# A change to a kernel

A Trainium2 kernel in raw Bass. Each change is traced through the code before it is run; then its result is given, and at the end why.

## The inputs

From the reference program:

~~~python
D_MODEL = 1024
BATCH = 1
SEQ = 256
DEPTH = 2
N_MIXERS = 2
N_META = 16
GDN_HEADS = 8
GDN_HEAD_DIM = 128
GDN_WIDTH = GDN_HEADS * GDN_HEAD_DIM
GDN_CONV = 4
CHUNK = 64
META_PAD = (-N_META) % CHUNK
SC_WIDTH = D_MODEL
SC_CONV = 3
D_FF = 2816
FFN_CONV = 3
N_LAYERS_A = (DEPTH + 1) // 2
N_LAYERS_B = DEPTH // 2
ALPHA = (2.0 * DEPTH) ** 0.25
BETA_INIT = (8.0 * DEPTH) ** -0.25
LN_EPS = 1e-5
RMS_EPS = 1e-6
L2_EPS = 1e-6
Q_BLOCK = 128
P_DIM = 256
MLA_HEADS = 8
MLA_NOPE = 64
MLA_ROPE = 32
MLA_V = 64
Q_LORA = 256
KV_LORA = 256
ROPE_BASE = 10000.0
SB_HEADS = 8
SB_DIM = 64
FOX_HEADS = 16
FOX_DIM = 64
D_FF_2 = ((-(-8 * D_MODEL // 3)) + 255) // 256 * 256
DEEPNORM_ALPHA = (2.0 * DEPTH) ** 0.25
DEEPNORM_BETA = (8.0 * DEPTH) ** -0.25
N_EVEN = (DEPTH + 1) // 2
N_ODD = DEPTH // 2
IN_A = Q_LORA + KV_LORA + MLA_ROPE
IN_B = 3 * SB_HEADS * SB_DIM
IN_C = 3 * FOX_HEADS * FOX_DIM + FOX_HEADS
MIX_A = MLA_HEADS * MLA_V + SB_HEADS * SB_DIM
def setup_inputs(seed=0):
    out = dict(first_inputs(seed))
    for name, value in second_inputs(seed + 1).items():
        if name != "x":
            out[name + "_2"] = value
    return out
def setup_inputs(seed=0):
    import zlib
    import numpy as np
    out = dict(_drawn_inputs(seed))
    spreads = {}
    factors = {'a_norm': 8.0, 'a_q_norm_2': 8.0, 'a_kv_norm_2': 8.0, 'ple_b_gate_2': 8.0}
    for name, (base, spread) in spreads.items():
        noise = np.random.default_rng([zlib.crc32(name.encode()), seed]).standard_normal(out[name].shape)
        drawn = base * np.exp(spread * noise) if base else spread * noise
        out[name] = __import__('jax').numpy.asarray(drawn.astype(out[name].dtype))
    for name, factor in factors.items():
        out[name] = (out[name] * factor).astype(out[name].dtype)
    return out
~~~

## The kernel

This version passes the check below. Parts that the changes do not touch are left out, as marked.

~~~python
from contextlib import ExitStack
import numpy as np
import concourse.bass as bass
from concourse import mybir
F32 = mybir.dt.float32
F32R = mybir.dt.float32r
ALU = mybir.AluOpType
ACT = mybir.ActivationFunctionType
AX = mybir.AxisListType.X
P = 128
D = 1024
KT = D // P
SEQ, META = 256, 16
L = SEQ + META
FF = 2816
FT = FF // P
HEADS_A = 8
CH = 64
# ... lines 19 to 23 left out
RING = 4
# ... lines 25 to 30 left out
U = {}
NU = 0
for _n, _c in _SIZES:
    U[_n] = NU
# ... lines 35 to 41 left out
    PC[_n] = NPC
    NPC += _c
# ... lines 44 to 50 stand in the diff
        at[name] = n
        n += c
    return at, n
CA, NCA = _columns(_CONST_A)
CB, NCB = _columns(_CONST_B)
NEG = -1.0e30
DOWN_ORDER = [4, 5, 6, 7, 0, 1, 2, 3]
def build(nc, w, h0, par, ca, cb, pin, out):
    with ExitStack() as ctx:
        sems = {}
        def S(name):
            if name not in sems:
                sems[name] = ctx.enter_context(nc.semaphore(name))
            return sems[name]
        def sb(name, shape, dt=F32, where=ctx):
            return where.enter_context(nc.sbuf_tensor(name, shape, dt))
# ... lines 67 to 80 left out
        bank = [ctx.enter_context(nc.psum_tensor(f"bank{i}", [P, 512], F32)) for i in range(8)]
        acc, misc = bank[:4], bank[4:]
        def C(name, rows=slice(0, P), n=None):
            n = dict(_CONST_A)[name] if n is None else n
            return con[rows, CA[name]:CA[name] + n]
# ... lines 86 to 96 left out
        with ExitStack() as gdn:
# ... lines 98 to 101 left out
            X = sb("X", [P, NPAIR, HEADS_A, CH], where=gdn)
# ... lines 103 to 109 left out
            eg_last = sb("eg_last", [P, NCH, 8], where=gdn)
# ... lines 111 to 113 left out
        av = sb("av", [P, 2, N_MIX])
        con_b = sb("con_b", [P, NCB])
# ... lines 116 to 125 stand in the diff
            a_lo = sb("a_lo", [P, FT, N_FFN0], F32R, where=ffn)
        with ExitStack() as ple:
            pp = sb("pp", [P, KT, SEQ], where=ple)
        with ExitStack() as att:
            c_hi = sb("c_hi", [P, 4, SEQ], F32R, where=att)
            c_lo = sb("c_lo", [P, 4, SEQ], F32R, where=att)
# ... lines 132 to 147 stand in the diff
        block = ctx.enter_context(nc.Block())
        def halves(t):
            return [slice(0, 64)] if t == 0 else [slice(0, 64), slice(64, 128)]
        def rows_of(t):
            return slice(0, 64) if t == 0 else slice(0, P)
        PAIR_AT = [0, CH, 3 * CH]
        def proj_out(gate, j):
            pair = (acc[(gate + 2) % RING], acc[(gate + 3) % RING]) if j == 0 else (misc[2], misc[3])
# ... lines 156 to 165 left out
        def _(sp):
# ... lines 167 to 180 left out
            for m in range(KT):
                sp.wait_ge(S("ple_h"), KT + m + 1)
# ... lines 183 to 196 left out
        def at(t, j, cols=slice(None)):
            return t[:, j, cols] if isinstance(j, int) else t[:, bass.ds(j, 1), cols].rearrange("p a n -> p (a n)")
        @block.tensor
        def _(pe):
# ... lines 201 to 284 left out
            for t in range(NPAIR):
# ... lines 286 to 295 left out
                for hd in range(HEADS_A):
                    for n, rows in enumerate(halves(t)):
                        cols = slice(PAIR_AT[t] + 64 * n, PAIR_AT[t] + 64 * n + 64)
# ... lines 299 to 304 left out
                cols = slice(PAIR_AT[t], PAIR_AT[t] + P)
# ... lines 306 to 360 left out
            for c in range(NCH):
                t, rows, cols = chunk_of(c)
# ... lines 363 to 368 left out
            for c in range(NCH):
                t, rows, cols = chunk_of(c)
# ... lines 371 to 411 left out
            def tokens(u0, tiles, xh, xl, banks):
                n = tiles // 2
                for j in range(n):
# ... lines 415 to 417 left out
                    for i in range(2):
                        for kk in range(2):
                            k = 2 * j + kk
                            wc = slice(kk * 512, kk * 512 + 512)
                            tk = slice(i * P, i * P + P)
# ... lines 423 to 443 left out
            pe.wait_ge(S("acc_used"), U["m_sbv"])
            tokens(U["m_sbv"], KT, x_hi, x_lo, acc)
            pe.wait_ge(S("c_ready"), 4)
            pe.wait_ge(S("acc_used"), U["m_uq"])
# ... lines 448 to 453 left out
            def scores_mla(hd):
                o = misc[hd % 2]
                kq = (k_m[0:96, hd, :], q_m[0:96, hd, :])
                pe.matmul(o[:, 0:128], kq[1][:, 0:P], kq[0][:, 0:P], start=True, stop=True)
# ... lines 458 to 474 stand in the diff
                    pe.wait_ge(S("sm_probs"), g + 1)
                    if g >= 2:
                        pe.wait_ge(S("sm_turned_copied"), g - 1)
                    o = misc[2 + hd % 2]
                    for j in range(3):
                        mm = pe.transpose(o[:, j * P:j * P + P], prob[:, g % 2, j * P:j * P + P], C("ident"))
                    mm.then_inc(S("sm_turned"), 1)
                def times_v(hd):
                    g = base + hd
                    pe.wait_ge(S("sm_turned_copied"), g + 1)
                    rows = slice(64 * (hd % 2), 64 * (hd % 2) + 64)
                    ob = acc[(hd // 2) % 4]
# ... lines 487 to 494 stand in the diff
                for hd in range(n + 1):
                    if hd + 2 < n:
                        score(hd + 2)
                    if hd < n:
                        turn(hd)
                    if hd >= 1:
                        times_v(hd - 1)
            o_base = [0]
            pe.wait_ge(S("acc_used"), U["m_out"])
            pe.wait_ge(S("con_b_in"), 16)
# ... lines 505 to 553 stand in the diff
                panels(up, 2 * FT, SEQ, True)
                down(dn, SEQ)
                def project(j):
                    if j == 0:
                        pe.wait_ge(S("p_split"), 1)
                        pe.wait_ge(S("acc_used"), proj)
# ... lines 560 to 565 left out
            panels(U["f_qk"], 16, SEQ)
# ... lines 567 to 577 stand in the diff
            panels(U["f_out"], 8, SEQ, True)
# ... lines 579 to 581 left out
        def _(act):
            A = nc.scalar.activation
            def split(u, s):
# ... lines 585 to 590 left out
                A(w_hi[:, slot, :], raw[:, slot, :], ACT.Copy).then_inc(S("hi_ready"), 1)
            def ahead(u, s):
                split(u + RING, s + RING)
            x_sets = [0]
            def layer_norm(n, N):
# ... lines 596 to 600 left out
                A(std[:, 0, 0:N], misc[1][:, 0:N], ACT.Sqrt, bias=eps[:, 0:1], scale=1.0 / D).then_inc(S("ln_std"), 1)
                for k in range(KT):
                    act.wait_ge(S("ln_scaled"), KT * n + k + 1)
                    A(x_hi[:, k, 0:N], r[:, k, 0:N], ACT.Identity, bias=par_col(f"ln_b{n}", k)).then_inc(S("x_hi"), 1)
# ... lines 605 to 610 left out
            for k in range(4):
                act.wait_ge(S(f"h0_in{k // 2}"), 16)
                A(x_hi[:, 2 * k:2 * k + 2, :], h[:, 2 * k:2 * k + 2, :], ACT.Copy).then_inc(S("x_hi"), 1)
# ... lines 614 to 634 left out
            tk = lambda i: tok[:, i, :, :]
# ... lines 636 to 682 left out
            for c in range(NCH):
                t, rows, cols = chunk_of(c)
# ... lines 685 to 715 left out
            def up_phase(u0, N, conv):
                base = ups[0] * FT
                cbase = sum(up_conv[:ups[0]]) * FT
                def pair(u, s, j):
# ... lines 720 to 723 left out
                    if conv is not None:
                        A(cv[:, par, 0:N - 2], acc[g][:, 0:N - 2], ACT.Copy, scale=par_col(conv, j * 3)).then_inc(S("ffn_tap0"), 1)
# ... lines 726 to 735 left out
                    A(at(a_hi, j, slice(0, M)), av[:, par, 0:M], ACT.Copy).then_inc(S("a_hi"), 1)
# ... lines 737 to 745 left out
            def b_tile(u, s, j):
                act.wait_ge(S("unit_done"), u + 1)
                act.wait_ge(S("b_cx"), j)
                A(av[:, 0, 0:N_FFN0], acc[s % RING][:, 0:N_FFN0], ACT.Copy).then_inc(S("b_c"), 1)
# ... lines 750 to 758 left out
            for k in range(4):
                A(x_hi[:, 2 * k:2 * k + 2, 0:N_B], r[:, 2 * k:2 * k + 2, 0:N_B], ACT.Copy).then_inc(S("x_hi"), 1)
            x_hi_n[0] += 4
            out_phase(U["b_out"], 8)
            layer_norm(2, N_B)
# ... lines 764 to 769 stand in the diff
                u = U["m_in"] + j
# ... lines 771 to 774 left out
            for j in range(2):
                act.wait_ge(S("c_sum"), j + 1)
                A(std[:, j, 0:SEQ], misc[j][:, 0:SEQ], ACT.Sqrt, bias=eps[:, 1:2], scale=1.0 / 256).then_inc(S("c_std"), 1)
            for j in range(4):
                act.wait_ge(S("c_normed"), j + 1)
                A(c_hi[:, j, :], r[:, 4 + j, 0:SEQ], ACT.Copy).then_inc(S("c_hi"), 1)
            act.wait_ge(S("acc_used"), U["m_sbqk"])
# ... lines 782 to 789 stand in the diff
                act.wait_ge(S("unit_done"), u + 1)
                ahead(u, u)
            A(v_s[:, 0, :], acc[0][:, :], ACT.Copy).then_inc(S("acc_used"), 2)
            A(v_s[:, 1, :], acc[1][:, :], ACT.Copy).then_inc(S("acc_used"), 2)
            for j in range(2):
                u = U["m_uq"] + j
                act.wait_ge(S("unit_done"), u + 1)
                for m in range(4):
                    A(q_m[0:64, 4 * j + m, :], (acc, misc)[j][m][0:64, 0:SEQ], ACT.Copy).then_inc(S("q_nope"), 1)
# ... lines 799 to 804 left out
            a.then_inc(S("acc_used"), 1)
# ... lines 806 to 809 left out
            A(v_m[:, 1, :], misc[1][:, :], ACT.Copy).then_inc(S("acc_used"), 1)
            ahead(u, u)
            def softmax_heads(n, base, ob):
                for hd in range(n):
                    g = base + hd
                    act.wait_ge(S("sm_max"), g + 1)
# ... lines 816 to 823 stand in the diff
                after(base + n - 1, n - 1, ob)
                o_high(n // 2 - 1, ob, pv(base + n))
            def after(g, hd, ob):
                act.wait_ge(S("sm_turned"), g + 1)
                if g >= 2:
                    act.wait_ge(S("pv_done"), pv(g - 1))
                A(probT[:, g % 2, :], misc[2 + hd % 2][:, 0:384], ACT.Copy).then_inc(S("sm_turned_copied"), 1)
                if hd % 2 and hd >= 3:
                    o_high(hd // 2 - 1, ob, pv(g - 1))
            def pv(g):
                return g if g <= 8 else g + 8
            def o_high(m, ob, pvs):
# ... lines 836 to 873 stand in the diff
                for j in range(2):
                    u = proj + j
                    act.wait_ge(S("unit_done"), u + 1)
                    if i == 1 and j == 0:
                        act.wait_ge(S("ple_h"), KT)
                    for m in range(4):
                        a = A(pp[:, 4 * j + m, :], proj_out(gate, j)[m], ACT.Copy)
                    a.then_inc(S("acc_used"), 1)
                    ahead(u, u)
                for m in range(KT):
                    u = gate + m
                    act.wait_ge(S("unit_done"), u + 1)
                    if m >= 2:
                        act.wait_ge(S("ple_h"), KT * i + m - 1)
                    A(sl[:, m % 2, 0:SEQ], acc[u % RING][:, 0:SEQ], ACT.Sigmoid, bias=par_col(f"ple_b{i}", m)).then_inc(S("acc_used"), 1)
                    ahead(u, u)
            ffn_and_ple(0, 5, U["up2"], U["down2"], U["proj0"], U["gate0"])
            act.wait_ge(S("ple_h"), KT)
            act.wait_ge(S("unit_done"), U["gate0"] + 8)
            for k in range(4):
                A(x_hi[:, 2 * k:2 * k + 2, 0:SEQ], h[:, 2 * k:2 * k + 2, 0:SEQ], ACT.Copy).then_inc(S("x_hi"), 1)
# ... lines 895 to 897 left out
            A(fl[0:16, 0, :], acc[u % RING][0:16, 0:SEQ], ACT.Identity, bias=prm[0:16, PC["b_f"]:PC["b_f"] + 1]).then_inc(S("acc_used"), 1)
            ahead(u, u)
# ... lines 900 to 907 stand in the diff
            act.wait_ge(S("f_act"), 1)
            A(fl[0:16, 1, :], fl[0:16, 1, :], ACT.Exp, scale=-1.0).then_inc(S("f_act"), 1)
# ... lines 910 to 923 stand in the diff
            layer_norm(6, SEQ)
            ffn_and_ple(1, 7, U["up3"], U["down3"], U["proj1"], U["gate1"])
        @block.vector
        def _(dve):
# ... lines 928 to 930 left out
            def split(u, s):
# ... lines 932 to 935 left out
                V.tensor_tensor(w_lo[:, slot, :], raw[:, slot, :], w_hi[:, slot, :].bitcast(F32), ALU.subtract).then_inc(S("lo_ready"), 1)
            def ahead(u, s):
                split(u + RING, s + RING)
# ... lines 939 to 944 left out
            def layer_norm(n, N):
                dve.wait_ge(S("ln_sum"), n + 1)
                mean = misc[0][:, 0:N].unsqueeze(1).to_broadcast([P, 2, N])
                for j in range(4):
                    t = r[:, 2 * j:2 * j + 2, 0:N]
                    V.scalar_tensor_tensor(out=t, in0=mean, scalar=-1.0 / D, in1=t, op0=ALU.mult, op1=ALU.add).then_inc(S("ln_centred"), 1)
# ... lines 951 to 953 left out
                for k in range(KT + 1):
# ... lines 955 to 957 left out
                    if k >= 1:
# ... lines 959 to 961 left out
                        V.scalar_tensor_tensor(out=x_lo[:, m, 0:N], in0=r[:, m, 0:N], scalar=par_col(f"ln_b{n}", m), in1=x_hi[:, m, 0:N].bitcast(F32), op0=ALU.add, op1=ALU.subtract).then_inc(S("x_ready"), 1)
# ... lines 963 to 974 left out
            dve.sem_inc(S("acc_used"), 1)
# ... lines 976 to 985 left out
                dve.sem_inc(S("acc_used"), 1)
# ... lines 987 to 989 left out
            tk = lambda i: tok[:, i, :, :]
# ... lines 991 to 1062 left out
            for lv in range(6):
                for t in range(NPAIR):
# ... lines 1065 to 1068 left out
                    mask = con[pr, CA["levels"] + lv * CH:CA["levels"] + lv * CH + CH].unsqueeze(1).to_broadcast([pr.stop, HEADS_A, CH])
# ... lines 1070 to 1110 left out
            for c in range(NCH):
                t, rows, cols = chunk_of(c)
# ... lines 1113 to 1116 left out
            for c in range(NCH):
                t, rows, cols = chunk_of(c)
# ... lines 1119 to 1166 left out
            def up_phase(u0, N, conv):
                base = ups[0] * FT
                cbase = sum(up_conv[:ups[0]]) * FT
                def pair(u, s, j):
# ... lines 1171 to 1185 left out
                    dve.sem_inc(S("acc_used"), 2)
# ... lines 1187 to 1212 left out
                dve.sem_inc(S("acc_used"), 3)
# ... lines 1214 to 1224 left out
            V.tensor_tensor(p_lo[:, :, :, :], p_raw[:, :, :, :], p_hi[:, :, :, :].bitcast(F32), ALU.subtract).then_inc(S("p_split"), 1)
            rope_rows, swap_rows = slice(64, 96), slice(96, 128)
            ropes = [0]
            def rope(dst, ps):
                n = ropes[0]
                a, b = rope_t[rope_rows, 0, :], rope_t[rope_rows, 1, :]
                V.tensor_tensor(a, ps[swap_rows, 0:SEQ], CBv("rope", swap_rows), ALU.mult)
                V.tensor_tensor(b, ps[rope_rows, 0:SEQ], CBv("rope", rope_rows), ALU.mult).then_inc(S("rope_parts"), 1)
# ... lines 1233 to 1235 left out
            dve.wait_ge(S("con_b_in"), 16)
            for j in range(5):
                u = U["m_in"] + j
                dve.wait_ge(S("unit_done"), u + 1)
                if j < 4:
                    dve.wait_ge(S("c_sq"), j + 1)
                    V.tensor_copy(r[:, j, 0:SEQ], acc[u % RING][:, 0:SEQ]).then_inc(S("acc_used"), 1)
                else:
                    rope(rope_t[rope_rows, 0, :], acc[u % RING]).then_inc(S("acc_used"), 1)
                    dve.wait_ge(S("acc_used"), u + 1)
                    V.tensor_copy(k_m[rope_rows, :, :], rope_t[rope_rows, 0, :].unsqueeze(1).to_broadcast([32, 8, SEQ])).then_inc(S("k_rope"), 1)
# ... lines 1247 to 1253 left out
                    V.scalar_tensor_tensor(out=r[:, 4 + 2 * j + m, 0:SEQ], in0=r[:, 2 * j + m, 0:SEQ], scalar=par_col("q_norm" if j == 0 else "kv_norm", m), in1=sd, op0=ALU.mult, op1=ALU.mult).then_inc(S("c_normed"), 1)
            for j in range(4):
# ... lines 1256 to 1263 stand in the diff
                for m in range(4):
                    a = rope(q_m[rope_rows, 4 * j + m, :], (acc, misc)[j][m])
# ... lines 1266 to 1268 left out
                dve.sem_inc(S("acc_used"), 1)
                dve.sem_inc(S("uq_read"), 1)
                ahead(u, u)
            ahead(U["m_ukn"], U["m_ukn"])
# ... lines 1273 to 1279 stand in the diff
                    if hd < n:
# ... lines 1281 to 1297 stand in the diff
                        V.reciprocal(stat[:, pb, 1, :], stat[:, pb, 1, :]).then_inc(S("sm_recip"), 1)
                        dve.wait_ge(S("sm_recip"), g + 1)
                        V.tensor_scalar(prob[:, pb, 0:128], prob[:, pb, 0:128], stat[:, pb, 1, 0:1], None, ALU.mult)
                        V.tensor_scalar(prob[:, pb, 128:384], prob[:, pb, 128:384], stat[:, pb, 1, 1:2], None, ALU.mult).then_inc(S("sm_probs"), 1)
                    if hd >= 5 and hd % 2 == 1:
                        o_low((hd - 5) // 2, ob)
                for m in (n // 2 - 2, n // 2 - 1):
                    o_low(m, ob)
            def o_low(m, ob):
# ... lines 1307 to 1331 stand in the diff
            residual(U["m_out"], SEQ, 0)
            layer_norm(4, SEQ)
            def ffn_and_ple(i, n, up, dn, proj, gate):
                up_phase(up, SEQ, None)
                down_phase(dn, SEQ, 0)
# ... lines 1337 to 1339 left out
                for m in range(KT):
                    u = gate + m
                    dve.wait_ge(S("acc_used"), u + 1)
                    g = sl[:, m % 2, 0:SEQ]
                    link(V.tensor_tensor(g, g, pp[:, m, :], ALU.mult))
                    V.tensor_tensor(h[:, m, 0:SEQ], h[:, m, 0:SEQ], g, ALU.add).then_inc(S("ple_h"), 1)
                    ahead(u, u)
                dve.wait_ge(S("ple_h"), KT * (i + 1))
            ffn_and_ple(0, 5, U["up2"], U["down2"], U["proj0"], U["gate0"])
# ... lines 1349 to 1355 stand in the diff
            link(V.tensor_tensor_scan(fl[0:16, 3, :], fl[0:16, 0, :], fl[0:16, 2, :], 0.0, ALU.mult, ALU.add))
# ... lines 1357 to 1364 stand in the diff
            layer_norm(6, SEQ)
            ffn_and_ple(1, 7, U["up3"], U["down3"], U["proj1"], U["gate1"])
        @block.gpsimd
        def _(pool):
            pool.sem_inc(S("a_ready"), 2)
            def layer_norm(n, N):
                for k in range(KT):
                    pool.wait_ge(S("ln_scaled"), KT * n + k + 1)
                    nc.gpsimd.tensor_scalar(h[:, k, 0:N], r[:, k, 0:N], par_col(f"ln_b{n}", k), None, ALU.add).then_inc(S("ln_h"), 1)
            def low_parts(n, N):
                with pool.Fori(0, FT // 2) as i:
                    for b in range(2):
                        j = i * 2 + b
                        pool.wait_ge(S("a_hi"), j + (n * FT + 1))
                        nc.gpsimd.tensor_tensor(at(a_lo, j, slice(0, N)), av[:, b, 0:N],
                                                at(a_hi, j, slice(0, N)).bitcast(F32), ALU.subtract).then_inc(S("a_ready"), 1)
            layer_norm(0, N_MIX)
            low_parts(0, N_FFN0)
            layer_norm(1, N_FFN0)
# ... lines 1384 to 1393 stand in the diff
    a = np.zeros((P, NCA), np.float32)
    def put(into, cols, name, value):
        into[:, cols[name]:cols[name] + value.shape[1]] = value
    full = np.arange(P)[None, :]
# ... lines 1398 to 1422 left out
    inv = (1.0 / (np.float32(10000.0) ** (np.arange(0, dim, 2, dtype=np.float32) / np.float32(dim)))).astype(np.float32)
    ang = np.arange(SEQ, dtype=np.float32)[None, :] * inv[:, None]
    cos, sin = np.cos(ang).astype(np.float32), np.sin(ang).astype(np.float32)
    rope = np.zeros((P, SEQ), np.float32)
# ... lines 1427 to 1436 stand in the diff
    def panel(u, m):
        t = np.zeros((D, P), np.float32)
        t[:, :m.shape[1]] = m
        w[u] = t.reshape(KT, P, P).transpose(1, 0, 2).reshape(P, D)
# ... lines 1441 to 1470 left out
    rope = np.zeros((D, P), np.float32)
# ... lines 1472 to 1493 left out
def _parameters(v):
    par = np.zeros((P, NPC), np.float32)
    def put(name, a):
        t = a.reshape(-1, P, a.shape[1]).transpose(1, 0, 2).reshape(P, -1)
        par[:, PC[name]:PC[name] + t.shape[1]] = t
# ... lines 1499 to 1537 left out
~~~

## The check

Each version is built for the chip and then run in the instruction-level simulator with its race detector on. The run must end, and the outputs must be finite and agree with the reference within bounds. A version can fail by a data race, a semaphore race, a deadlock, NaN or inf, wrong values, a read of memory that it has not written, or a refusal by the build. The simulator fills memory that was never written with NaN and refuses most reads of bytes that still belong to an earlier tile.

## Change 1, to the kernel above

~~~diff
--- before.py
+++ after.py
@@ -44,7 +44,7 @@
 _CONST_A = [("ident", P), ("ones", P), ("half_ones", P), ("half_tri", P), ("tri64", CH), ("eye64", CH), ("incl", CH),
             ("levels", 6 * CH), ("pair_up", CH), ("one_col", 31), ("live0", 1)]
 _CONST_B = [("mla_mask", 384), ("fox_mask", 384), ("sb_mask", 384), ("sb_past", 384), ("neg_tri", P), ("neg_ones", P),
-            ("rope", SEQ), ("sel", 16 * P)]
+            ("rope", SEQ), ("sel", 16)]
 def _columns(names):
     at, n = {}, 0
     for name, c in names:
@@ -116,10 +116,11 @@
         p_raw = sb("p_raw", [P, 2, 2, SEQ])
         p_hi = sb("p_hi", [P, 2, 2, SEQ], F32R)
         p_lo = sb("p_lo", [P, 2, 2, SEQ], F32R)
-        smx = sb("smx", [P, 2, 384])
+        smx = sb("smx", [P, 4, 384])
         prob = sb("prob", [P, 2, 384])
         probT = sb("probT", [P, 2, 384])
-        sb_log = sb("sb_log", [P, 2, 384])
+        sel_r = sb("sel_r", [P, 16 * P], F32R)
+        mask_r = sb("mask_r", [P, 2, P], F32R)
         stat = sb("stat", [P, 2, 3, 2])
         with ExitStack() as ffn:
             a_hi = sb("a_hi", [P, FT, N_FFN0], F32R, where=ffn)
@@ -132,16 +133,18 @@
             q_m = sb("q_m", [P, 8, SEQ], where=att)
             k_m = sb("k_m", [P, 8, SEQ], where=att)
             v_m = sb("v_m", [P, 2, 512], where=att)
-            q_s = sb("q_s", [P, 4, SEQ], where=att)
-            k_s = sb("k_s", [P, 4, SEQ], where=att)
+            k_s = sb("k_s", [P, 8, SEQ], F32R, where=att)
+            q_s = sb("q_s", [P, 8, SEQ], F32R, where=att)
+            q_sl = sb("q_sl", [P, 8, SEQ], F32R, where=att)
             v_s = sb("v_s", [P, 2, 512], where=att)
             rope_t = sb("rope_t", [P, 2, SEQ], where=att)
         with ExitStack() as fox:
-            q_f = sb("q_f", [P, 8, SEQ], where=fox)
-            k_f = sb("k_f", [P, 8, SEQ], where=fox)
+            q_f = sb("q_f", [P, 16, SEQ], F32R, where=fox)
+            k_f = sb("k_f", [P, 16, SEQ], F32R, where=fox)
+            k_fl = sb("k_fl", [P, 16, SEQ], F32R, where=fox)
             v_f = sb("v_f", [P, 2, 2, 512], where=fox)
-            fl = sb("fl", [P, 5, SEQ], where=fox)
-            dcum_col = sb("dcum_col", [P, 2, 16], where=fox)
+            dn = sb("dn", [P, SEQ], F32R, where=fox)
+        fl = r[:, 0:5, 0:SEQ]
         up_conv = [1, 1, 0, 0]
         def CBv(name, rows=slice(0, P)):
             return con_b[rows, CB[name]:CB[name] + dict(_CONST_B)[name]]
@@ -458,17 +461,17 @@
                 return pe.matmul(o[:, 128:384], kq[1][:, P:SEQ], kq[0][:, 0:SEQ], start=True, stop=True)
             def scores_fox(hd):
                 o = misc[hd % 2]
-                rows = slice(64 * (hd % 2), 64 * (hd % 2) + 64)
-                k, q = k_f[rows, hd // 2, :], q_f[rows, hd // 2, :]
-                sel = con_b[0:16, CB["sel"] + hd * P:CB["sel"] + hd * P + P]
-                pe.matmul(o[:, 0:128], q[:, 0:P], k[:, 0:P], start=True, stop=False)
-                pe.matmul(o[:, 0:128], sel, fl[0:16, 4, 0:P], start=False, stop=True)
-                pe.matmul(o[:, 128:384], q[:, P:SEQ], k[:, 0:SEQ], start=True, stop=False)
-                return pe.matmul(o[:, 128:384], sel, fl[0:16, 4, 0:SEQ], start=False, stop=True)
+                q, k, kl = q_f[:, hd, :], k_f[:, hd, :], k_fl[:, hd, :]
+                sel = sel_r[:, hd * P:hd * P + P]
+                for tk, cols, n in ((slice(0, P), slice(0, 128), P), (slice(P, SEQ), slice(128, 384), SEQ)):
+                    pe.matmul(o[:, cols], q[:, tk], k[:, 0:n], start=True, stop=False)
+                    pe.matmul(o[:, cols], q[:, tk], kl[:, 0:n], start=False, stop=False)
+                    mm = pe.matmul(o[:, cols], sel, dn[:, 0:n], start=False, stop=True)
+                return mm
             def softmax_heads(n, base, scores, v):
                 def score(hd):
                     if base + hd >= 2:
-                        pe.wait_ge(S("sm_masked"), base + hd - 1)
+                        pe.wait_ge(S("sm_max"), base + hd - 1)
                     scores(hd).then_inc(S("sm_scores"), 1)
                 def turn(hd):
                     g = base + hd
@@ -487,8 +490,7 @@
                     if hd % 2 == 0 and hd >= 8:
                         pe.wait_ge(S("o_split"), o_base[0] + hd // 2 - 3)
                     pT = probT[:, g % 2, :]
-                    pe.matmul(ob[rows, 0:128], v(0, hd), pT[:, 0:128], start=True, stop=True)
-                    pe.matmul(ob[rows, 128:256], v(0, hd), pT[:, 128:256], start=True, stop=False)
+                    pe.matmul(ob[rows, 0:256], v(0, hd), pT[:, 0:256], start=True, stop=False)
                     pe.matmul(ob[rows, 128:256], v(1, hd), pT[:, 256:384], start=False, stop=True).then_inc(S("pv_done"), 1)
                 score(0)
                 score(1)
@@ -505,49 +507,46 @@
             pe.wait_ge(S("m_ready"), 1)
             softmax_heads(8, 0, scores_mla, lambda i, hd: v_m[:, i, hd * 64:hd * 64 + 64])
             o_base[0] = 4
-            def sb_ops(hd):
-                rows = slice(64 * (hd % 2), 64 * (hd % 2) + 64)
-                return k_s[rows, hd // 2, :], q_s[rows, hd // 2, :]
             def sb_z(hd):
-                k, q = sb_ops(hd)
-                if hd >= 2:
-                    pe.wait_ge(S("sb_rem"), hd - 1)
-                else:
-                    pe.wait_ge(S("sm_masked"), 8)
-                o = misc[hd % 2]
-                pe.matmul(o[:, 0:256], k[:, 0:P], q[:, 0:SEQ], start=True, stop=True)
-                pe.matmul(o[:, 256:384], k[:, P:SEQ], q[:, P:SEQ], start=True, stop=True).then_inc(S("sb_logits"), 1)
-            def sb_sums(hd):
-                k, q = sb_ops(hd)
-                rem = prob[:, hd % 2, :]
-                pe.wait_ge(S("sb_rem"), hd + 1)
-                if hd >= 2:
-                    pe.wait_ge(S("sb_min"), hd - 1)
+                if hd >= 4:
+                    pe.wait_ge(S("sb_att"), hd - 3)
+                elif hd < 2:
+                    pe.wait_ge(S("sm_max"), 8)
                 else:
                     pe.wait_ge(S("sm_turned_copied"), 8)
-                o = misc[2 + hd % 2]
+                o = misc[hd]if hd < 4 else misc[hd - 4]
+                k, q, ql = k_s[:, hd, :], q_s[:, hd, :], q_sl[:, hd, :]
                 pe.matmul(o[:, 0:256], k[:, 0:P], q[:, 0:SEQ], start=True, stop=False)
-                pe.matmul(o[:, 0:256], CBv("neg_tri"), rem[:, 0:256], start=False, stop=False)
-                pe.matmul(o[:, 128:256], CBv("neg_ones"), rem[:, 256:384], start=False, stop=True)
-                pe.matmul(o[:, 256:384], k[:, P:SEQ], q[:, P:SEQ], start=True, stop=False)
-                pe.matmul(o[:, 256:384], CBv("neg_tri"), rem[:, 256:384], start=False, stop=True).then_inc(S("sb_sum"), 1)
-            sb_z(0)
-            sb_z(1)
-            for pair in range(4):
-                heads = (2 * pair, 2 * pair + 1)
-                for hd in heads:
+                pe.matmul(o[:, 0:256], k[:, 0:P], ql[:, 0:SEQ], start=False, stop=False)
+                pe.matmul(o[:, 0:128], mask_r[:, 1, :], mask_r[:, 0, :], start=False, stop=False)
+                pe.matmul(o[:, 256:384], k[:, P:SEQ], q[:, P:SEQ], start=False, stop=False)
+                pe.matmul(o[:, 256:384], k[:, P:SEQ], ql[:, P:SEQ], start=False, stop=False)
+                pe.matmul(o[:, 256:384], mask_r[:, 1, :], mask_r[:, 0, :], start=False, stop=True).then_inc(S("sb_logits"), 1)
+            def sb_sums(hd):
+                pe.wait_ge(S("sb_rem"), hd + 1)
+                o, rem = misc[hd % 4], prob[:, hd % 2, :]
+                pe.matmul(o[:, 0:256], CBv("neg_tri"), rem[:, 0:256], start=False, stop=False, skip_group_check=True)
+                pe.matmul(o[:, 128:256], CBv("neg_ones"), rem[:, 256:384], start=False, stop=False, skip_group_check=True)
+                pe.matmul(o[:, 256:384], CBv("neg_tri"), rem[:, 256:384], start=False, stop=True, skip_group_check=True).then_inc(S("sb_sum"), 1)
+            def sb_times_v(hd):
+                pe.wait_ge(S("sb_att"), hd + 1)
+                rows = slice(64 * (hd % 2), 64 * (hd % 2) + 64)
+                ob = acc[hd // 2]
+                if hd % 2 == 0:
+                    pe.wait_ge(S("o_split"), hd // 2 + 1)
+                weights = probT[:, hd % 2, :]
+                pe.matmul(ob[rows, 0:256], v_s[:, 0, hd * 64:hd * 64 + 64], weights[:, 0:256], start=True, stop=False)
+                pe.matmul(ob[rows, 128:256], v_s[:, 1, hd * 64:hd * 64 + 64], weights[:, 256:384], start=False, stop=True).then_inc(S("pv_done"), 1)
+            pe.wait_ge(S("mask_set"), 1)
+            for hd in range(3):
+                sb_z(hd)
+            for hd in range(9):
+                if hd < 8:
                     sb_sums(hd)
-                    if hd + 2 < 8:
-                        sb_z(hd + 2)
-                for hd in heads:
-                    pe.wait_ge(S("sb_att"), hd + 1)
-                    rows = slice(64 * (hd % 2), 64 * (hd % 2) + 64)
-                    ob = acc[pair]
-                    if hd % 2 == 0:
-                        pe.wait_ge(S("o_split"), pair + 1)
-                    weights = probT[:, hd % 2, :]
-                    pe.matmul(ob[rows, 0:256], v_s[:, 0, hd * 64:hd * 64 + 64], weights[:, 0:256], start=True, stop=False)
-                    pe.matmul(ob[rows, 128:256], v_s[:, 1, hd * 64:hd * 64 + 64], weights[:, 256:384], start=False, stop=True).then_inc(S("pv_done"), 1)
+                if hd >= 1:
+                    sb_times_v(hd - 1)
+                if hd + 3 < 8:
+                    sb_z(hd + 3)
             panels(U["m_out"], 8, SEQ, True)
             layer_norm(4, U["m_out"], SEQ, False)
             def ffn_and_ple(i, n, up, dn, proj, gate):
@@ -567,11 +566,8 @@
             for g in range(2):
                 pe.wait_ge(S("acc_used"), U["f_v"] + 4 * g)
                 tokens(U["f_v"] + 4 * g, KT, x_hi, x_lo, acc)
-            pe.wait_ge(S("dcum"), 1)
-            for i in range(2):
-                mm = pe.transpose(misc[0][:, i * 16:i * 16 + 16], fl[0:16, 3, i * P:i * P + P], C("ident", slice(0, 16), 16))
-            mm.then_inc(S("dcum_turned"), 1)
-            pe.wait_ge(S("dcum_copied"), 1)
+            pe.wait_ge(S("dn_ready"), 1)
+            pe.wait_ge(S("sel_set"), 1)
             pe.wait_ge(S("acc_used"), U["f_out"])
             o_base[0] = 8
             softmax_heads(16, 8, scores_fox, lambda i, hd: v_f[:, i, hd // 8, (hd % 8) * 64:(hd % 8) * 64 + 64])
@@ -764,6 +760,9 @@
             up_phase(U["up1"], N_B, "f_conv1")
             down_phase(U["down1"])
             layer_norm(3, SEQ)
+            act.wait_ge(S("con_b_in"), 16)
+            A(mask_r[:, 0, :], CBv("sb_mask")[:, 0:P], ACT.Copy)
+            A(mask_r[:, 1, :], C("ident"), ACT.Copy).then_inc(S("mask_set"), 1)
             act.wait_ge(S("p_in"), 16)
             A(p_hi[:, :, :, :], p_raw[:, :, :, :], ACT.Copy).then_inc(S("p_hi"), 1)
             for j in range(5):
@@ -782,8 +781,15 @@
             for j in range(8):
                 u = U["m_sbqk"] + j
                 act.wait_ge(S("unit_done"), u + 1)
-                dst = (q_s if j < 4 else k_s)[:, j % 4, :]
-                A(dst, acc[u % RING][:, 0:SEQ], ACT.Copy, scale=0.125 if j < 4 else 1.0).then_inc(S("acc_used"), 1)
+                o, g = acc[u % RING], 2 * (j % 4)
+                if j < 4:
+                    A(q_s[0:64, g, :], o[0:64, 0:SEQ], ACT.Copy, scale=0.125)
+                    A(q_s[64:128, g + 1, :], o[64:128, 0:SEQ], ACT.Copy, scale=0.125).then_inc(S("s_hi"), 1)
+                    A(q_s[64:128, g, :], o[0:64, 0:SEQ], ACT.Copy, scale=0.125)
+                    A(q_s[0:64, g + 1, :], o[64:128, 0:SEQ], ACT.Copy, scale=0.125).then_inc(S("s_read"), 1)
+                else:
+                    A(k_s[0:64, g, :], o[0:64, 0:SEQ], ACT.Copy)
+                    A(k_s[64:128, g + 1, :], o[64:128, 0:SEQ], ACT.Copy).then_inc(S("s_hi"), 1)
                 ahead(u, u)
             for j in range(4):
                 u = U["m_sbv"] + j
@@ -816,8 +822,8 @@
                     if g >= 2:
                         act.wait_ge(S("sm_turned"), g - 1)
                     pb = g % 2
-                    A(prob[:, pb, 0:128], smx[:, pb, 0:128], ACT.Exp, bias=stat[:, pb, 0, 0:1], accum_out=stat[:, pb, 1, 0:1])
-                    A(prob[:, pb, 128:384], smx[:, pb, 128:384], ACT.Exp, bias=stat[:, pb, 0, 1:2],
+                    A(prob[:, pb, 0:128], smx[:, pb, 0:128], ACT.Exp, bias=stat[:, pb, 0, 0:1], scale=-1.0, accum_out=stat[:, pb, 1, 0:1])
+                    A(prob[:, pb, 128:384], smx[:, pb, 128:384], ACT.Exp, bias=stat[:, pb, 0, 1:2], scale=-1.0,
                       accum_out=stat[:, pb, 1, 1:2]).then_inc(S("sm_exp"), 1)
                     if hd >= 1:
                         after(g - 1, hd - 1, ob)
@@ -836,38 +842,37 @@
                 act.wait_ge(S("pv_done"), pvs)
                 A(x_hi[:, ob + m, 0:SEQ], acc[m % 4][:, 0:SEQ], ACT.Copy).then_inc(S("x_hi"), 1)
             softmax_heads(8, 0, 0)
-            def sb_exp(hd):
-                pb = hd % 2
+            act.preload_act_table_set("natural_log_exp_and_others")
+            def sb_soft(hd):
+                z = smx[:, hd % 4, :]
                 act.wait_ge(S("sb_logits"), hd + 1)
-                A(smx[:, pb, :], misc[pb][:, 0:384], ACT.Abs).then_inc(S("sb_abs"), 1)
+                if hd >= 4:
+                    act.wait_ge(S("sb_rem"), hd - 3)
+                A(z, misc[hd % 4][:, 0:384], ACT.Abs).then_inc(S("sb_abs"), 1)
                 act.wait_ge(S("sb_abs"), hd + 1)
-                A(smx[:, pb, :], smx[:, pb, :], ACT.Exp, scale=-1.0).then_inc(S("sb_exp"), 1)
-            def sb_ln(hd):
+                A(z, z, ACT.Exp, scale=-1.0).then_inc(S("sb_exp"), 1)
                 act.wait_ge(S("sb_exp"), hd + 1)
-                A(smx[:, hd % 2, :], smx[:, hd % 2, :], ACT.Ln, bias=1.0).then_inc(S("sb_ln"), 1)
+                A(z, z, ACT.Ln, bias=1.0).then_inc(S("sb_ln"), 1)
             def sb_att(hd):
-                act.wait_ge(S("sb_min"), hd + 1)
+                act.wait_ge(S("sb_sum"), hd + 1)
                 if hd >= 2:
                     act.wait_ge(S("pv_done"), 8 + hd - 1)
-                A(probT[:, hd % 2, :], sb_log[:, hd % 2, :], ACT.Exp).then_inc(S("sb_att"), 1)
-            sb_exp(0)
-            sb_exp(1)
-            for pair in range(4):
-                heads = (2 * pair, 2 * pair + 1)
-                for hd in heads:
-                    sb_ln(hd)
-                if pair:
-                    o_high(pair - 1, 4, 8 + 2 * pair)
-                if pair < 3:
-                    for hd in heads:
-                        sb_exp(hd + 2)
-                for hd in heads:
-                    sb_att(hd)
+                A(probT[:, hd % 2, :], misc[hd % 4][:, 0:384], ACT.Exp).then_inc(S("sb_att"), 1)
+            sb_soft(0)
+            sb_soft(1)
+            for hd in range(8):
+                if hd + 2 < 8:
+                    sb_soft(hd + 2)
+                sb_att(hd)
+                if hd % 2 and hd >= 3:
+                    o_high(hd // 2 - 1, 4, 8 + hd - 1)
             o_high(3, 4, 16)
             x_hi_n[0] += 8
             out_phase(U["m_out"], 8)
             layer_norm(4, SEQ)
             def ffn_and_ple(i, n, up, dn, proj, gate):
+                if i == 0:
+                    A(sel_r[:, :].rearrange("p (a n) -> p a n", a=16), CBv("sel").unsqueeze(2).to_broadcast([P, 16, P]), ACT.Copy).then_inc(S("sel_set"), 1)
                 up_phase(up, SEQ, None)
                 down_phase(dn)
                 layer_norm(n, SEQ)
@@ -900,8 +905,15 @@
             for j in range(16):
                 u = U["f_qk"] + j
                 act.wait_ge(S("unit_done"), u + 1)
-                dst = (q_f if j < 8 else k_f)[:, j % 8, :]
-                A(dst, acc[u % RING][:, 0:SEQ], ACT.Copy, scale=0.125 if j < 8 else 1.0).then_inc(S("acc_used"), 1)
+                o, g = acc[u % RING], 2 * (j % 8)
+                if j < 8:
+                    A(q_f[0:64, g, :], o[0:64, 0:SEQ], ACT.Copy, scale=0.125)
+                    A(q_f[64:128, g + 1, :], o[64:128, 0:SEQ], ACT.Copy, scale=0.125).then_inc(S("f_hi"), 1)
+                else:
+                    A(k_f[0:64, g, :], o[0:64, 0:SEQ], ACT.Copy)
+                    A(k_f[64:128, g + 1, :], o[64:128, 0:SEQ], ACT.Copy).then_inc(S("f_hi"), 1)
+                    A(k_f[64:128, g, :], o[0:64, 0:SEQ], ACT.Copy)
+                    A(k_f[0:64, g + 1, :], o[64:128, 0:SEQ], ACT.Copy).then_inc(S("f_read"), 1)
                 ahead(u, u)
             act.wait_ge(S("acc_used"), U["f_f"] + 1)
             A(fl[0:16, 1, :], fl[0:16, 0, :], ACT.Abs).then_inc(S("f_act"), 1)
@@ -910,14 +922,16 @@
             act.wait_ge(S("f_act"), 2)
             A(fl[0:16, 1, :], fl[0:16, 1, :], ACT.Ln, bias=1.0).then_inc(S("f_act"), 1)
             for g in range(2):
+                if g == 1:
+                    act.wait_ge(S("dcum"), 1)
+                    act.wait_ge(S("fox_zero"), 1)
+                    A(dn[0:16, :], fl[0:16, 4, :], ACT.Copy).then_inc(S("dn_hi"), 1)
                 for j in range(4):
                     u = U["f_v"] + 4 * g + j
                     act.wait_ge(S("unit_done"), u + 1)
                     ahead(u, u)
                 A(v_f[:, 0, g, :], acc[0][:, :], ACT.Copy).then_inc(S("acc_used"), 2)
                 A(v_f[:, 1, g, :], acc[1][:, :], ACT.Copy).then_inc(S("acc_used"), 2)
-            act.wait_ge(S("dcum_turned"), 1)
-            A(dcum_col[:, :, :], misc[0][:, 0:32].rearrange("p (a n) -> p a n", a=2), ACT.Copy).then_inc(S("dcum_copied"), 1)
             softmax_heads(16, 8, 0)
             x_hi_n[0] += 8
             out_phase(U["f_out"], 8)
@@ -1256,8 +1270,23 @@
                 dve.wait_ge(S("c_hi"), j + 1)
                 dve.wait_ge(S("c_normed"), j + 1)
                 V.tensor_tensor(c_lo[:, j, :], r[:, 4 + j, 0:SEQ], c_hi[:, j, :].bitcast(F32), ALU.subtract).then_inc(S("c_ready"), 1)
-            for j in range(12):
-                ahead(U["m_sbqk"] + j, U["m_sbqk"] + j)
+            for j in range(8):
+                u = U["m_sbqk"] + j
+                o, g = acc[u % RING], 2 * (j % 4)
+                hi, lo, c = (q_s, q_sl, 0.125) if j < 4 else (k_s, k_s, 1.0)
+                even, odd = (slice(0, 64), slice(64, 128)) if j < 4 else (slice(64, 128), slice(0, 64))
+                dve.wait_ge(S("s_hi"), j + 1)
+                if j < 4:
+                    dve.wait_ge(S("s_read"), j + 1)
+                if j == 0:
+                    dve.wait_ge(S("q_sl_zero"), 1)
+                V.scalar_tensor_tensor(out=lo[even, g, :], in0=o[0:64, 0:SEQ], scalar=c, in1=hi[0:64, g, :].bitcast(F32), op0=ALU.mult, op1=ALU.subtract)
+                V.scalar_tensor_tensor(out=lo[odd, g + 1, :], in0=o[64:128, 0:SEQ], scalar=c, in1=hi[64:128, g + 1, :].bitcast(F32), op0=ALU.mult, op1=ALU.subtract).then_inc(S("s_lo"), 1)
+                dve.wait_ge(S("s_lo"), j + 1)
+                dve.sem_inc(S("acc_used"), 1)
+                ahead(u, u)
+            for j in range(4):
+                ahead(U["m_sbv"] + j, U["m_sbv"] + j)
             for j in range(2):
                 u = U["m_uq"] + j
                 dve.wait_ge(S("unit_done"), u + 1)
@@ -1273,7 +1302,7 @@
             ahead(U["m_ukv"], U["m_ukv"])
             dve.wait_ge(S("k_rope"), 1)
             dve.sem_inc(S("m_ready"), 1)
-            def softmax_heads(n, base, scale, mask, ob, dcum):
+            def softmax_heads(n, base, scale, mask, ob):
                 for hd in range(n + 1):
                     g = base + hd
                     pb = g % 2
@@ -1281,17 +1310,9 @@
                         dve.wait_ge(S("sm_scores"), g + 1)
                         if g >= 2:
                             dve.wait_ge(S("sm_exp"), g - 1)
-                        s = smx[:, pb, :]
-                        if dcum is None:
-                            V.scalar_tensor_tensor(out=s, in0=misc[hd % 2][:, 0:384], scalar=scale, in1=mask, op0=ALU.mult, op1=ALU.add).then_inc(S("sm_masked"), 1)
-                        else:
-                            V.scalar_tensor_tensor(out=s[:, 0:128], in0=misc[hd % 2][:, 0:128], scalar=dcum[:, 0, hd:hd + 1], in1=mask[:, 0:128], op0=ALU.add, op1=ALU.add)
-                            V.scalar_tensor_tensor(out=s[:, 128:384], in0=misc[hd % 2][:, 128:384], scalar=dcum[:, 1, hd:hd + 1], in1=mask[:, 128:384], op0=ALU.add, op1=ALU.add).then_inc(S("sm_masked"), 1)
-                        dve.wait_ge(S("sm_masked"), g + 1)
-                        V.tensor_reduce(stat[:, pb, 2, 0:1], s[:, 0:128], AX, ALU.max)
-                        V.tensor_reduce(stat[:, pb, 2, 1:2], s[:, 128:384], AX, ALU.max).then_inc(S("sm_top"), 1)
-                        dve.wait_ge(S("sm_top"), g + 1)
-                        V.tensor_scalar(stat[:, pb, 0, :], stat[:, pb, 2, :], -1.0, None, ALU.mult).then_inc(S("sm_max"), 1)
+                        for cols, j in ((slice(0, 128), 0), (slice(128, 384), 1)):
+                            v = V.tensor_tensor_reduce(out=smx[:, pb, cols], in0=misc[hd % 2][:, cols], in1=mask[:, cols], scale=-scale, scalar=3.0e38, op0=ALU.add, op1=ALU.min, accum_out=stat[:, pb, 0, j:j + 1])
+                        v.then_inc(S("sm_max"), 1)
                     if hd >= 1:
                         g, pb = g - 1, (g - 1) % 2
                         dve.wait_ge(S("sm_exp"), g + 1)
@@ -1307,25 +1328,14 @@
                 x_hi_n[0] += 1
                 dve.wait_ge(S("x_hi"), x_hi_n[0])
                 V.tensor_tensor(x_lo[:, ob + m, 0:SEQ], acc[m % 4][:, 0:SEQ], x_hi[:, ob + m, 0:SEQ].bitcast(F32), ALU.subtract).then_inc(S("o_split"), 1)
-            softmax_heads(8, 0, 96.0 ** -0.5, CBv("mla_mask"), 0, None)
-            for pair in range(4):
-                for hd in (2 * pair, 2 * pair + 1):
-                    pb = hd % 2
-                    rem = prob[:, pb, :]
-                    dve.wait_ge(S("sb_ln"), hd + 1)
-                    if hd >= 2:
-                        dve.wait_ge(S("sb_sum"), hd - 1)
-                    V.scalar_tensor_tensor(out=rem, in0=misc[pb][:, 0:384], scalar=0.0, in1=smx[:, pb, :], op0=ALU.max, op1=ALU.add).then_inc(S("sb_soft"), 1)
-                    dve.wait_ge(S("sb_soft"), hd + 1)
-                    V.tensor_tensor(rem, rem, CBv("sb_past"), ALU.mult).then_inc(S("sb_rem"), 1)
-                if pair:
-                    o_low(pair - 1, 4)
-                for hd in (2 * pair, 2 * pair + 1):
-                    pb = hd % 2
-                    dve.wait_ge(S("sb_sum"), hd + 1)
-                    if hd >= 2:
-                        dve.wait_ge(S("sb_att"), hd - 1)
-                    V.scalar_tensor_tensor(out=sb_log[:, pb, :], in0=misc[2 + pb][:, 0:384], scalar=0.0, in1=CBv("sb_mask"), op0=ALU.min, op1=ALU.add).then_inc(S("sb_min"), 1)
+            softmax_heads(8, 0, 96.0 ** -0.5, CBv("mla_mask"), 0)
+            for hd in range(8):
+                dve.wait_ge(S("sb_ln"), hd + 1)
+                if hd >= 2:
+                    dve.wait_ge(S("sb_sum"), hd - 1)
+                V.scalar_tensor_tensor(out=prob[:, hd % 2, :], in0=misc[hd % 4][:, 0:384], scalar=0.0, in1=smx[:, hd % 4, :], op0=ALU.max, op1=ALU.add).then_inc(S("sb_rem"), 1)
+                if hd % 2 and hd >= 3:
+                    o_low(hd // 2 - 1, 4)
             o_low(3, 4)
             dve.wait_ge(S("o_split"), 8)
             dve.sem_inc(S("x_ready"), KT)
@@ -1349,7 +1359,20 @@
             x_low(h, SEQ, 2)
             ahead(U["f_f"], U["f_f"])
             for j in range(16):
-                ahead(U["f_qk"] + j, U["f_qk"] + j)
+                u = U["f_qk"] + j
+                o, g = acc[u % RING], 2 * (j % 8)
+                hi, lo, c = (q_f, q_f, 0.125) if j < 8 else (k_f, k_fl, 1.0)
+                even, odd = (slice(64, 128), slice(0, 64)) if j < 8 else (slice(0, 64), slice(64, 128))
+                dve.wait_ge(S("f_hi"), j + 1)
+                if j == 8:
+                    dve.wait_ge(S("fox_zero"), 1)
+                if j >= 8:
+                    dve.wait_ge(S("f_read"), j - 7)
+                V.scalar_tensor_tensor(out=lo[even, g, :], in0=o[0:64, 0:SEQ], scalar=c, in1=hi[0:64, g, :].bitcast(F32), op0=ALU.mult, op1=ALU.subtract)
+                V.scalar_tensor_tensor(out=lo[odd, g + 1, :], in0=o[64:128, 0:SEQ], scalar=c, in1=hi[64:128, g + 1, :].bitcast(F32), op0=ALU.mult, op1=ALU.subtract).then_inc(S("f_lo"), 1)
+                dve.wait_ge(S("f_lo"), j + 1)
+                dve.sem_inc(S("acc_used"), 1)
+                ahead(u, u)
             dve.wait_ge(S("f_act"), 3)
             link(V.scalar_tensor_tensor(out=fl[0:16, 2, :], in0=fl[0:16, 0, :], scalar=0.0, in1=fl[0:16, 1, :], op0=ALU.min, op1=ALU.subtract))
             link(V.memset(fl[0:16, 0, :], 1.0))
@@ -1357,8 +1380,10 @@
             V.tensor_scalar(fl[0:16, 4, :], fl[0:16, 3, :], -1.0, None, ALU.mult).then_inc(S("dcum"), 1)
             for j in range(8):
                 ahead(U["f_v"] + j, U["f_v"] + j)
-            dve.wait_ge(S("dcum_copied"), 1)
-            softmax_heads(16, 8, 1.0, CBv("fox_mask"), 0, dcum_col)
+                if j == 4:
+                    dve.wait_ge(S("dn_hi"), 1)
+                    V.tensor_tensor(dn[32:48, :], fl[0:16, 4, :], dn[0:16, :].bitcast(F32), ALU.subtract).then_inc(S("dn_ready"), 1)
+            softmax_heads(16, 8, 1.0, CBv("fox_mask"), 0)
             dve.wait_ge(S("o_split"), 16)
             dve.sem_inc(S("x_ready"), KT)
             residual(U["f_out"], SEQ, 0)
@@ -1384,10 +1409,15 @@
             layer_norm(2, N_B)
             low_parts(1, N_FFN1)
             layer_norm(3, SEQ)
+            nc.gpsimd.memset(q_sl[:, :, :].bitcast(F32), 0.0).then_inc(S("q_sl_zero"), 1)
             for n in range(2):
                 layer_norm(4 + 2 * n, SEQ)
                 low_parts(2 + n, SEQ)
                 layer_norm(5 + 2 * n, SEQ)
+                if n == 0:
+                    pool.wait_ge(S("ple_h"), KT)
+                    nc.gpsimd.memset(k_fl[:, :, :].bitcast(F32), 0.0)
+                    nc.gpsimd.memset(dn[:, :].bitcast(F32), 0.0).then_inc(S("fox_zero"), 1)
 def _constants():
     p, f = np.arange(P)[:, None], np.arange(CH)[None, :]
     pc = p % CH
@@ -1427,10 +1457,11 @@
     rope[64:96] = np.concatenate([cos, cos])
     rope[96:128] = np.concatenate([-sin, sin])
     put(b, CB, "rope", rope)
-    sel = np.zeros((P, 16, P))
+    sel = np.zeros((P, 16))
     for hd in range(16):
         sel[hd, hd] = 1.0
-    put(b, CB, "sel", sel.reshape(P, 16 * P))
+        sel[32 + hd, hd] = 1.0
+    put(b, CB, "sel", sel)
     return a, b
 def _stream(v):
     w = np.zeros((NU, P, D), np.float32)
~~~

### Trace

1. Hunks in order.
 - `_CONST_B`: `sel` shrinks from 2048 to 16 columns.
 - SBUF: `smx` has 4 slots, `sb_log` goes, `sel_r` and `mask_r` come; `k_s`, `q_s`, `q_sl` have 8 slots in F32R; `q_f`, `k_f`, `k_fl` have 16; `dn` is new; `fl` becomes a view of `r`; `dcum_col` goes.
 - PE: `scores_fox` takes three matmuls per part, `sm_max` replaces `sm_masked`, `times_v` merges two matmuls, the sb block runs over `misc[0..3]`, and the dcum transposes go.
 - ACT: `mask_set`, `s_hi`, `s_read`, exp with `scale=-1.0`, `sb_soft`, `sel_set`, `f_hi`, `f_read`, `dn_hi`.
 - DVE: low parts, `tensor_tensor_reduce`, a shorter sb loop, `dn_ready`.
 - Pool: zeroing of `q_sl`, `k_fl`, `dn`.
 - Host: `sel[32 + hd, hd]`.

2. Space. `att` was 42 KiB and becomes 58. `fox` becomes 16·3+8+1 = 57 KiB. `ffn` is 2·22·N_FFN0·4, by a guess at `N_FFN0` near 47 KiB, so that shared region grows by about 11 KiB on that guess. Outside it, `sel_r` +8, `mask_r` +1, `smx` +3, `sb_log` −3 and `con_b` about −8 come to roughly +1. The other allocations are left out, so no total can be formed. This remains a risk.

3. Does the sb operand layout give the full product? Even head g: `q_s` rows 0:64 are high and 64:128 the same high part; `k_s` rows 0:64 are high, and DVE writes low at `even = slice(64, 128)`. So `k·q` is kh·qh + kl·qh. `q_sl` has low in 0:64 and zeros elsewhere, which adds kh·ql. The odd head mirrors this through `odd`. Correct.

4. Can ACT and DVE read one `acc` bank together? The Trainium skill's page on PSUM says that two engines on one bank and quadrant collide, reads included. For j<4 ACT makes four reads; DVE waits for `s_hi` j+1 and `s_read` j+1. For j=4..7 `s_hi` sits on ACT's last read. In fox, j<8 ends at `f_hi`, and j=8..15 waits for `f_read` j−7, from 1 to 8. No overlap.

5. `acc_used` over `m_sbqk`: ACT gave 8 and DVE now gives 8, each after `s_lo` j+1. ACT's `+2` for `v_s` comes after a `unit_done` that needed those eight. `f_qk` has the same form with 16. The counts agree, and no wait there can be met by another engine's increment.

6. Who clears `q_sl` before DVE writes it? Pool does, after `layer_norm(3)`, when the down phase has already used the aliased `a_hi`/`a_lo`. DVE waits for `q_sl_zero` at j=0. `k_fl` and `dn` are cleared after `ple_h` ≥ 8, so the last read of `pp` is over; ACT waits for `fox_zero` before `dn`, DVE before `k_fl` at j=8.

7. The sb banks. `sb_z(0)` and `sb_z(1)` wait for `sm_max` 8, which frees misc[0] and misc[1]. Heads 2 and 3 wait for `sm_turned_copied` 8, which frees misc[2] and misc[3]. Head 4 waits for `sb_att` 1 and head 7 for 4, each the last reader of its bank.

8. Written-bits. `start=True` on columns 0:256 clears the bank's bits, so `o[:, 256:384]` with `start=False` overwrites at first and then adds. `sb_sums` adds to the same bank later; the heads between use other banks, so no clear reaches it. Engine reads leave the bits alone. Whether a group check takes the 256:384 start inside the open group is not shown; the clear covers the bank, which makes it consistent.

9. Deadlock trips. PE issues z0, z1, z2, then sums0 (rem 1), z3. Trip 1: sums1, tv0 (att 1), z4 (att 1). ACT: soft0, soft1, soft2, att0 (sum 1), soft3 (z3 issued), att1 (sum 2), soft4 (z4 needs att 1, done). At hd=3, att3 needs sums3, which needs `sb_rem` 4; DVE gives it before `o_low(0)`. `o_high(0,4,10)` needs tv1, issued in PE trip 2. Last: att7 needs sums7 and rem 8; `o_low(2)` follows rem 8; `o_high(3,4,16)` needs tv7 in trip 8. The chain drains.

10. Reuse of slots. `smx` slot hd%4 waits for `sb_rem` hd−3. `prob` hd%2 waits for `sb_sum` hd−1; for hd<2 the logits of PE follow the transposes, and matmuls complete in order by the skill's page on TensorE. `probT` waits for `pv_done` 8+hd−1.

11. Mask arithmetic. The identity matmul adds `sb_mask[:, 0:P]` to both diagonal blocks. At −1e30, Abs gives 1e30, Exp gives 0, Ln gives 0 and max gives 0, so `rem` is 0 and `sb_past` is not needed if both masks share a support; the lines that fill them are left out. The dropped `min` only clipped rounding.

12. Softmax. `smx` = −scale·(score+mask), its minimum is −max, and Exp(−smx + stat) = exp(s−max). MLA's mask is now scaled to about −1e29, still dead. Each call has one PSUM input and one SBUF input. Removing every `sm_masked` and `sm_top` increment also removes their waits. DVE's write of `smx` and `stat` waits for `sm_exp` g−1.

13. Fox. q rows are high and low, `k_f` high twice, `k_fl` low with zeros: three products again. `sel_r` adds dn[hd]+dn[32+hd], the high and low parts of −D_j. The lost D_i is constant per row and cancels. For `times_v`, blocks 0:256 share key tile 0, so the merge holds.

14. `dn` order: DVE gives `dcum` before the `f_v` loop; ACT at g=1 copies and gives `dn_hi`; DVE at j=4 writes `dn[32:48]`; PE waits for `dn_ready` after both token groups. DVE's `ahead(f_v+4)` needs only ACT work placed after that copy. No cycle. `fl` in `r`: the normalised `r` was last used before the `ple_h` updates of `h`, and `residual(U["f_out"])` writes it after the heads.

15. Legality. Starts 0, 32 and 64 are used with 16 or 64 partitions, and SBUF input pairs share a start. Zeroing through `bitcast(F32)` before F32R matmul reads could meet a builder check; the Trainium skill does not say. `preload_act_table_set` is likewise only a name here.

16. Weighing. No printed ordering fault was found. The riskiest new access is the later accumulation into `misc[hd % 4]` after ACT and DVE have read it, closed by `pe.wait_ge(S("sb_rem"), hd + 1)`. What remains is refusal by the build, through space or F32R rules, then a mask mismatch in left-out lines. The forecast is a pass.

Verdict before the run: it passes the check (chance of passing: 77 in 100).

### Result

The version passed the check. It also gave the right result on a Trainium2 chip.

## Why change 1 passed

A near version failed with a data race:

~~~text
PsumBankConflict: PSUM bank conflict (core 0): DVE READ(bank2) and the earlier Activation READ(bank2) both use PSUM bank 2, partitions 0-31, and nothing orders them: the earlier instruction is Activation instruction #584 and engine DVE is only synchronized with Activation instructions through #583.
Prior Instruction I-8114 : ACT Activation out=[dt.float32r@q_s_set+131072:[[2048, 64], [1, 256]]] in=[dt.float32@bank2_set:[[512, 64], [1, 256]], 0, 0.125, 0] func=ActivationFunctionType.Copy 
[cut]
~~~

From that version to this one:

~~~diff
--- before.py
+++ after.py
@@ -1277,4 +1277,6 @@
                 even, odd = (slice(0, 64), slice(64, 128)) if j < 4 else (slice(64, 128), slice(0, 64))
                 dve.wait_ge(S("s_hi"), j + 1)
+                if j < 4:
+                    dve.wait_ge(S("s_read"), j + 1)
                 if j == 0:
                     dve.wait_ge(S("q_sl_zero"), 1)
@@ -1282,6 +1284,4 @@
                 V.scalar_tensor_tensor(out=lo[odd, g + 1, :], in0=o[64:128, 0:SEQ], scalar=c, in1=hi[64:128, g + 1, :].bitcast(F32), op0=ALU.mult, op1=ALU.subtract).then_inc(S("s_lo"), 1)
                 dve.wait_ge(S("s_lo"), j + 1)
-                if j < 4:
-                    dve.wait_ge(S("s_read"), j + 1)
                 dve.sem_inc(S("acc_used"), 1)
                 ahead(u, u)
@@ -1367,9 +1367,9 @@
                 if j == 8:
                     dve.wait_ge(S("fox_zero"), 1)
+                if j >= 8:
+                    dve.wait_ge(S("f_read"), j - 7)
                 V.scalar_tensor_tensor(out=lo[even, g, :], in0=o[0:64, 0:SEQ], scalar=c, in1=hi[0:64, g, :].bitcast(F32), op0=ALU.mult, op1=ALU.subtract)
                 V.scalar_tensor_tensor(out=lo[odd, g + 1, :], in0=o[64:128, 0:SEQ], scalar=c, in1=hi[64:128, g + 1, :].bitcast(F32), op0=ALU.mult, op1=ALU.subtract).then_inc(S("f_lo"), 1)
                 dve.wait_ge(S("f_lo"), j + 1)
-                if j >= 8:
-                    dve.wait_ge(S("f_read"), j - 7)
                 dve.sem_inc(S("acc_used"), 1)
                 ahead(u, u)
~~~

The easiest place to break was two engines reading one `acc` bank. For q tiles, Activation reads `o` four times: two copies end at `s_hi`, two more at `s_read`. DVE then reads the same `o` in its two subtractions. Their operands need only the `s_hi` copies, so data dependence alone does not show the hazard. `dve.wait_ge(S("s_read"), j + 1)`, placed before the subtractions, keeps them apart.

The near version had that wait after them. Its message names DVE READ(bank2) against Activation instruction #584, with DVE synchronized only through #583. #584 writes `q_s` at offset 131072 = 64 × 2048, partition 64, first head slot, with scale 0.125: `A(q_s[64:128, g, :], o[0:64, 0:SEQ], ...)` at j = 0, the first copy after the `s_hi` increment. The same move was made for `f_read` in the k half of `f_qk`; the message does not name that site, so a conflict there is likely but not run separately.

The deciding rule, in the message and on the skill's PSUM page, is that two engines may not use one bank and quadrant unordered, reads included. The k tiles of `m_sbqk` need no extra wait, since their last read carries `s_hi`; the q tiles of `f_qk` need none, since theirs carries `f_hi`.

The trace in hindsight. Step 4 decided it: it counted ACT's four reads and required both `s_hi` and `s_read` before DVE reads; the near version had only the `s_hi` wait there. Step 16 named the accumulation into `misc[hd % 4]` as riskiest; the near failure lay at step 4's site instead.

The passing build settles the space doubt of step 2 and the `bitcast(F32)` and `preload_act_table_set` doubts of step 15; the passing run settles the group check of step 8. Correct values settle for this test the mask support assumed in step 11. Step 2's "near 47 KiB" rested on the left-out `N_FFN0`, which is 260, so `ffn` is near 45 KiB and the growth about 13; step 11 rested on left-out mask lines, and step 12 on an unseen mask value.

To carry over. When a change gives a PSUM bank and quadrant a second reading engine, order that engine's reads against every read of that bank and quadrant by the first engine, and not merely after the copy whose result it needs.
